# A change to a kernel

A Trainium2 kernel in raw Bass. Each change is traced through the code before it is run; then its result is given, and at the end why.

## The inputs

From the reference program:

~~~python
D_MODEL = 1024
BATCH = 1
SEQ = 256
DEPTH = 1
A_HEADS = 8
A_HEAD_DIM = 64
A_WIDTH = A_HEADS * A_HEAD_DIM
IDX_HEADS = 4
IDX_DIM = 64
TOPK_MAX = 256
B_HEADS = 8
B_NOPE_DIM = 64
B_ROPE_DIM = 32
B_QK_DIM = B_NOPE_DIM + B_ROPE_DIM
B_V_DIM = 64
B_WIDTH = B_HEADS * B_V_DIM
Q_LORA = 256
KV_LORA = 128
ROPE_THETA = 10000.0
REL_BUCKETS = 32
REL_MAX_DIST = 128
N_BRANCHES = 2
D_FF = 4 * D_MODEL
Q_BLOCK = 128
EPS = 1e-6
NEG_INF = -1e30
IN_SIZES = (A_WIDTH, A_HEAD_DIM, A_HEAD_DIM, IDX_HEADS * IDX_DIM, IDX_DIM, IDX_HEADS,
            Q_LORA, KV_LORA, B_ROPE_DIM, N_BRANCHES * D_MODEL)
D_IN = sum(IN_SIZES)
DEPTH_2 = 2
N_MIXERS = 2
N_HEADS = 16
HEAD_DIM = 64
ATTN_WIDTH = N_HEADS * HEAD_DIM
A_KV_HEADS = 2
A_WINDOW = 128
B_KV_HEADS = 2
CMP_BLOCK = 32
CMP_STRIDE = 16
CMP_HIDDEN = 256
SEL_BLOCK = 64
SEL_TOPK = 16
SEL_LOCAL = 2
B_WINDOW = 512
REL_MAX_DIST_2 = 1024
D_FF_2 = -(-(8 * D_MODEL) // (3 * 256)) * 256
BLOCK_Q = 128
SEL_QCHUNK = 64
RMS_EPS = 1e-6
def setup_inputs(seed=0):
    out = dict(first_inputs(seed))
    for name, value in second_inputs(seed + 1).items():
        if name != "x":
            out[name + "_2"] = value
    return out
def setup_inputs(seed=0):
    import zlib
    import numpy as np
    out = dict(_drawn_inputs(seed))
    spreads = {}
    factors = {'b_gate': 8.0,
     'q_latent_norm_g': 8.0,
     'kv_latent_norm_g': 8.0,
     'mlp_norm_g': 3.018,
     'attn_norm_2': 3.616,
     'a_b_qkv_2': 4.778,
     'a_sinks_2': 4.181,
     'b_cmp_pos_2': 4.162}
    for name, (base, spread) in spreads.items():
        noise = np.random.default_rng([zlib.crc32(name.encode()), seed]).standard_normal(out[name].shape)
        drawn = base * np.exp(spread * noise) if base else spread * noise
        out[name] = jnp.asarray(drawn.astype(out[name].dtype))
    for name, factor in factors.items():
        out[name] = (out[name] * factor).astype(out[name].dtype)
    return out
~~~

## The kernel

This version passes the check below. Parts that the changes do not touch are left out, as marked.

~~~python
import math
from contextlib import ExitStack
import numpy as np
import concourse.bass as bass
from concourse import mybir
from concourse.alu_op_type import AluOpType as ALU
F32 = mybir.dt.float32
F32R = mybir.dt.float32r
BF16 = mybir.dt.bfloat16
I32 = mybir.dt.int32
ACT = mybir.ActivationFunctionType
AX = mybir.AxisListType
# ... lines 13 to 25 left out
NC = (T - 32) // 16 + 1
# ... lines 27 to 80 left out
def weight_slots():
# ... lines 82 to 130 left out
    for layer in range(2):
        if layer == 1:
# ... lines 133 to 135 left out
            begin("cmp")
# ... lines 137 to 161 left out
def build_program(nc, A, out):
    ctx = ExitStack()
    with ctx:
# ... lines 165 to 198 left out
        biasC = sb("biasC", [P, NT, NC, 16])
# ... lines 200 to 210 left out
        ckh = sb("ckh", [P, 2, NC], F32R)
        ckl = sb("ckl", [P, 2, NC], F32R)
# ... lines 213 to 246 left out
        xch = sb("xch", [P, 2, 16 * 2 * NC], F32R, where=s4)
        xcl = sb("xcl", [P, 2, 16 * 2 * NC], F32R, where=s4)
# ... lines 249 to 291 left out
        c_hid = area(work, 13184, 2, 2, 2 * NC)
        c_v = area(work, 13334, 2, HD)
        gate48 = area(work, 13462, NT, 48)
        c_tmp = area(work, 21888, 3, 4 * 2 * NC)
        y_out = area(work, 0, NT, D)
        xc_raw = area(work, 18304, 2, 16 * 2 * NC)
        rope_tmp = area(work, 16768, 4, MH * MR // 2)
        psum = [ctx.enter_context(nc.psum_tensor(f"bank{i}", [P, 512], F32)) for i in range(8)]
# ... lines 300 to 365 left out
        v_free = sem("ffn_pair_done")
        sq_step = sem("relu_times_root")
        glu_seq = sem("glu_order")
        cx_hi = sem("compressor_in_hi")
        cx_done = sem("compressor_in_done")
        cg = sem("gelu_steps")
        x_pos = sem("compressor_positions_added")
        g48_e = sem("branch_gates_exp_done")
        cg_in = sem("gelu_argument_ready")
        cg_e = sem("gelu_exp_done")
        tab_in = sem("shifted_table_loaded")
        thr_in = sem("thresholds_loaded")
        norm_done_c = sem("latents_normalised")
        stored = sem("out_stored")
        ST = {k: v[1] for k, v in STAGE.items()}
        SL = {k: v[0] for k, v in STAGE.items()}
        N_VEC, N_CONST, N_LATE = 12, 9, 7
        block = ctx.enter_context(nc.Block())
        def tile_view(ring, n):
            _, kc, _, _, width = TILES[n]
            return ring[n % HL][:, 0:kc * width].rearrange("p (k n) -> p k n", k=kc)
        def raw_view(n):
            s, kc, pitch, c0, width = TILES[n]
            return raw[s % RAW][:, 0:kc * pitch].rearrange("p (k n) -> p k n", k=kc)[:, :, c0:c0 + width]
        last_tile = {}
        for n, t in enumerate(TILES):
            last_tile[t[0]] = n
        def head(buf, h):
            return buf[HD * (h % 2):HD * (h % 2) + HD, h // 2, :]
        UNITS = []
        for t in range(NT):
            UNITS.append(dict(name="mla", t=t, nk=P * (t + 1), scale=MQ ** -0.5, y=4,
                              q=lambda h, t=t: mq[0:MQ, h, P * t:P * t + P],
                              k=lambda h, t=t: mk[0:MQ, h, 0:P * (t + 1)],
                              v=lambda h, c: mv[:, c, h, :],
                              bias=lambda h, t=t: causal[t][:, :]))
        for t in range(NT):
            UNITS.append(dict(name="dsa", t=t, nk=P * (t + 1), scale=HD ** -0.5, y=0,
                              q=lambda h, t=t: head(aq, h)[:, P * t:P * t + P],
                              k=lambda h, t=t: ak[HD * (h % 2):HD * (h % 2) + HD, 0:P * (t + 1)],
                              v=lambda h, c: av[:, c, :],
                              bias=lambda h, t=t: bias1[t][:, h, :]))
        for g in range(2):
            for t in range(NT):
                UNITS.append(dict(name="swa", t=t, nk=P * (t + 1), scale=HD ** -0.5, y=4 * g, sink=g,
                                  q=lambda h, t=t, g=g: qs[:, 8 * g + h, P * t:P * t + P],
                                  k=lambda h, t=t, g=g: (kh[:, 0, g, 0:P * (t + 1)], kl[:, 0, g, 0:P * (t + 1)]),
                                  v=lambda h, c, g=g: v2[:, 0, c, HD * g:HD * g + HD],
                                  bias=lambda h, t=t, g=g: bias2[:, 8 * g + h, P * (1 - t):T]))
        for g in range(2):
            for w in range(2):
                for t in range(NT):
                    u = dict(name=("slc", "win")[w], t=t, nk=P * (t + 1), scale=HD ** -0.5, branch=1 + w, g=g,
                             q=lambda h, t=t, g=g: qs[:, 8 * g + h, P * t:P * t + P],
                             k=lambda h, t=t, g=g, w=w: (kh[:, w, g, 0:P * (t + 1)], kl[:, w, g, 0:P * (t + 1)]),
                             v=lambda h, c, g=g, w=w: v2[:, w, c, HD * g:HD * g + HD],
                             bias=lambda h, t=t, g=g: bias2[:, 8 * g + h, P * (1 - t):T])
                    u["first"] = w == 0
                    UNITS.append(u)
        for g in range(2):
# ... lines 426 to 432 stand in the diff
        FIRST_UNIT = {"one": 0, "swa": 4, "nsa": 8}
# ... lines 434 to 441 stand in the diff
                return s_full(u, k)[:, :, NC * UNITS[u]["g"]:NC * UNITS[u]["g"] + NC]
            return s_full(u, k)
        def t_out(u, k):
            C, rows = (UNITS[u]["nk"] + P - 1) // P, min(P, UNITS[u]["nk"])
            return psum[T_BANK + k % 2][0:rows, 0:2 * C * P].rearrange("p (j c q) -> p j c q", j=2, c=C)
        EVA = (["ak", "iq0", "tables0", "tables1", "biasC", "iq1", "ik", "cq0", "cq1", "ckv", "krT", "aq0", "aq1", "aq2", "aq3",
                "uq00", "uq01", "uq10", "uq11", "qT0", "qT1", "qT2", "qT3"]
               + ["svT", "vslcT", "g48T", "vwinT", "kcmp", "vcmp", "craw0", "craw1", "chid", "xo0", "xo2"])
        EVD = ["cols", "oh_up", "av", "iw", "kr", "ukv00", "ukv01", "ukv10", "ukv11", "kT0", "kT1", "kT2", "kT3",
               "sq0", "sq1", "sq2", "sq3", "sk", "sq4", "sv", "sq5", "sq6", "sq7",
               "nq0", "nq1", "nq2", "nq3", "kslc", "kwin", "vslc", "nq4", "vwin", "g48", "nq5", "nq6", "nq7",
               "ck", "cv", "xo1", "xo3"]
        ev = {n: (ev_act, i + 1) for i, n in enumerate(EVA)} | {n: (ev_dve, i + 1) for i, n in enumerate(EVD)}
        NORM = {}
        for i, n in enumerate(["attn", "mlp", "mid", "attn2_0", "ffn2_0", "attn2_1", "ffn2_1", "final"]):
            NORM[n] = i
        PAIR = {n: i for i, n in enumerate(n for n in NORM if n != "mid")}
        SUM_OF = {"mlp": "out", "mid": "ff2", "ffn2_0": "wo0", "attn2_1": "down0", "ffn2_1": "wo1", "final": "down1"}
        SUMMED = list(SUM_OF)
        SQ_AT, _n = {}, 0
        BY_POOL = {name: 4 if name in ("ffn2_0", "ffn2_1") else 7 for name in SUMMED}
        for name in NORM:
            SQ_AT[name] = _n
            _n += KC - BY_POOL[name] if name in SUMMED else 4
        SUM_AT, _n = {}, 0
        for name in SUMMED:
            SUM_AT[name] = _n
            _n += BY_POOL[name] + 1
        VARW = [(n, {"cq": 256, "ckv": 128}.get(n, D)) for n in
                ["attn", "cq", "ckv", "mlp", "mid", "attn2_0", "ffn2_0", "attn2_1", "ffn2_1", "final"]]
        LATE = {"mlp": "out", "ffn2_0": "wo0", "ffn2_1": "wo1"}
        LATE_OF = {v: k for k, v in LATE.items()}
        H_AT, ND_AT, _n, _m = {}, {}, 0, 0
        for name in PAIR:
            H_AT[name], ND_AT[name] = _n, _m
            _n += 8 if name in LATE else 4
            _m += 0 if name in LATE else 4
        FF_NORM = {"ff1": "mlp", "gu0": "ffn2_0", "gu1": "ffn2_1"}
        NORM_G = {"attn": COL["attn_norm_g"], "mlp": COL["mlp_norm_g"], "attn2_0": COL["attn_norm_2"],
                  "ffn2_0": COL["ffn_norm_2"], "attn2_1": COL["attn_norm_2"] + 8, "ffn2_1": COL["ffn_norm_2"] + 8}
        LAST_HALF = {"out": 0, "wo0": KC, "wo1": KC}
        RES = {"out": 1, "ff2": 2, "mid": 3, "wo0": 4, "down0": 5, "wo1": 6, "down1": 7}
        CHUNK0 = {"ff1": 0, "gu0": FF1 // P, "gu1": FF1 // P + FF2 // P}
        GLU0 = {"gu0": 3, "gu1": 3 + 3 * (FF2 // P)}
        LOOP = {"ff1": (8, 3, 1, 1024), "ff2": (8, 3, 1, 256), "gu0": (8, 5, 0, 512), "gu1": (8, 5, 0, 512),
                "down0": (4, 3, 1, 256), "down1": (4, 3, 1, 256)}
        def norm_var_bank(i):
            return 2 + i % 2
        def x_ready(pe_or, name, fc):
            pe_or.wait_ge(x_done, 8 * RES[name] + fc + 1)
        fills = [0] * 8
        filled = {}
        @block.tensor
        def _(pe):
            released = {}
            def open_bank(b, reader):
                if b in released:
                    pe.wait_ge(*released[b])
                released[b] = reader
            def close_bank(mm, name, b):
# ... lines 502 to 589 left out
            for j in range(2):
# ... lines 591 to 593 left out
                if j == 0:
# ... lines 595 to 604 left out
                    for t in range(NT):
                        for c in range(NC):
                            at = P * t - 16 * c + 225
                            for i in range(3):
                                mm = pe.matmul(psum[4][:, 16 * (NC * t + c):16 * (NC * t + c) + 16],
# ... lines 610 to 619 left out
            for t in range(NT):
                nk = P * (t + 1)
                for e in range(2):
                    b = 4 + 2 * t + e
                    open_bank(b, (relu_idx, 2 * t + e + 1))
                    for j in range(2):
                        mm = pe.matmul(psum[b][:, nk * j:nk * j + nk], iq[64 * e:64 * e + 64, j, P * t:P * t + P],
                                       ik[64 * e:64 * e + 64, 0:nk], start=True, stop=True)
# ... lines 628 to 695 left out
            def scores(u):
                U = UNITS[u]
                for k in range(4):
                    open_bank(S_BANK + k, (s_seen, 4 * u + k + 1))
# ... lines 700 to 706 left out
                    close_bank(mm, f"S{u}{k}", S_BANK + k)
            def transposes(u, groups=(0, 1, 2, 3)):
                U = UNITS[u]
                rows = min(P, U["nk"])
                for k in groups:
                    pe.wait_ge(p_ready, 4 * u + k + 1)
                    open_bank(T_BANK + k % 2, (pt_ready, 4 * u + k + 1))
                    o = t_out(u, k)
                    for j in range(2):
                        for c in range(o.shape[2]):
                            h = PAIRS[k] + 2 * j
                            mm = pe.transpose(o[:, j, c, :], s_buf[u % 2][:, h, rows * c:rows * c + rows], ident[:, :])
                    close_bank(mm, f"T{u}{k}", T_BANK + k % 2)
            def values(u):
                U = UNITS[u]
                rows, C = min(P, U["nk"]), (U["nk"] + P - 1) // P
# ... lines 723 to 731 left out
            def rows_to_columns(u):
                i = Y_UNITS.index(u)
                if "branch" in UNITS[u]:
# ... lines 735 to 737 left out
                src = y_acc[UNITS[u]["g"]][UNITS[u]["t"]] if "branch" in UNITS[u] else y_tok
# ... lines 739 to 832 left out
            for layer in range(2):
# ... lines 834 to 885 left out
                else:
# ... lines 887 to 913 left out
                    def compressor(i):
                        kv, j = i // 4, i % 4
                        m = ST["cmp"] + i
# ... lines 917 to 920 left out
                        wh, wl = tile_view(w_hi, m), tile_view(w_lo, m)
                        for k in range(4):
                            jp = 4 * j + k
                            at = slice(2 * NC * jp, 2 * NC * (jp + 1))
                            mm = mm3(half(0)[0:2 * NC, :], xch[:, kv, at], xcl[:, kv, at],
                                     wh[:, k, :], wl[:, k, :], jp == 0, jp == 15)
                        mm.then_inc(tiles_done, 1)
                    transposes(10, (0, 1))
                    pe.wait_ge(*ev["nq7"])
                    scores(12)
                    transposes(10, (2, 3))
                    pe.wait_ge(*ev["vwin"])
                    values(10)
                    projected(14, 0, "vcmp")
                    transposes(11, (0, 1))
                    scores(13)
                    transposes(11, (2, 3))
                    values(11)
                    for i in range(3):
                        compressor(i)
                    transposes(12, (0, 1))
                    compressor(3)
                    transposes(12, (2, 3))
                    scores(14)
                    values(12)
                    compressor(4)
                    transposes(13, (0, 1))
                    compressor(5)
                    transposes(13, (2, 3))
                    scores(15)
                    values(13)
                    compressor(6)
                    compressor(7)
                    transposes(14, (0, 1))
                    pe.wait_ge(*ev["craw1"])
                    open_bank(0, ev["chid"])
                    for kv in range(2):
                        for f in range(2):
                            at = 2 * NC * (2 * kv + f)
                            mm = pe.transpose(psum[0][:, at:at + 2 * NC], craw[0:2 * NC, kv, P * f:P * f + P],
                                              ident[0:2 * NC, 0:2 * NC])
                    close_bank(mm, "chid", 0)
                    transposes(14, (2, 3))
                    values(14)
                    transposes(15, (0, 1))
                    pe.wait_ge(cg, 1)
                    pe.wait_ge(late_in, 16 * N_LATE)
                    open_bank(0, ev["ck"])
                    for f in range(2):
                        mm = pe.matmul(half(0)[0:HD, 0:2 * NC], cw2[:, 0, f, :], c_hid[:, 0, f, :], start=(f == 0), stop=(f == 1))
                    close_bank(mm, "ck", 0)
                    open_bank(2, ev["cv"])
                    for g in range(2):
                        for f in range(2):
                            mm = pe.matmul(half(2)[0:NC, HD * g:HD * g + HD], c_hid[:, 1, f, NC * g:NC * g + NC],
                                           cw2[:, 1, f, :], start=(f == 0), stop=(f == 1))
                    close_bank(mm, "cv", 2)
                    transposes(15, (2, 3))
                    values(15)
# ... lines 980 to 991 stand in the diff
                    rows_to_columns(17)
                    transposes(18, (2, 3))
                    values(18)
                    first_half(0, 2)
                    transposes(19, (0, 1))
                    first_half(1, 3)
                    rows_to_columns(18)
                    transposes(19, (2, 3))
                    first_half(2, 4)
                    values(19)
                    for fc in range(3, 7):
                        first_half(fc, 2 + fc % 3)
                    rows_to_columns(19)
                    first_half(7, 3)
                square_projection(f"wo{layer}", yh, yl, lambda k: (y_done, 8 + 4 * layer))
                main_variance(f"ffn2_{layer}")
                for b in range(2):
                    pe.wait_ge(*released[b])
                name = f"gu{layer}"
                stage_loop(name, lambda i, n0, more: up_tiles(i, n0, more, name))
                up_tiles(5, ST[name] + 40, 0, name, 4)
                name = f"down{layer}"
                stage_loop(name, lambda i, n0, more: down_tiles(i, n0, more, name))
                for b in range(2):
                    released[b] = (x_done, 8 * RES[name] + 7 + b)
            main_variance("final")
            for b in (0, 2, 1, 3):
                pe.wait_ge(norm_done, ND_AT["final"] + 2 + 2 * (b % 2))
                open_bank(4 + b, ev[f"xo{b}"])
                for k in range(4):
                    mm = pe.transpose(psum[4 + b][:, P * k:P * k + P],
                                      bigc[:, 4 * (b % 2) + k, P * (b // 2):P * (b // 2) + P], ident[:, :])
                close_bank(mm, f"xo{b}", 4 + b)
        @block.scalar
        def _(act):
            ordered = [0]
            next_hi = [0]
            def step(ins):
                ordered[0] += 1
                ins.then_inc(act_seq, 1)
            def settled():
                act.wait_ge(act_seq, ordered[0])
            def split_high(n, turn=0, more=0):
                slot = TILES[n][0]
                act.wait_ge(raw_full[slot % RAW], 32 * (slot // RAW + 1) + turn)
                if n >= HL:
                    act.wait_ge(tiles_done, n - HL + 1 + more)
                act.activation(tile_view(w_hi, n), raw_view(n), ACT.Copy).then_inc(hi_done, 1)
            def prefetch(n):
                while next_hi[0] <= min(n, len(TILES) - 1):
                    split_high(next_hi[0])
                    next_hi[0] += 1
            def tile(n):
                prefetch(n + 3)
                act.wait_ge(tiles_done, n + 1)
            def half(b, j=0):
                return psum[b][:, T * j:T * j + T]
            act.dma_start(ident[:, :], A["c_ident"]).then_inc(ident_in, 16)
            loads = [(rows_b[:, :], A["b_cmp_pos_2"][0].rearrange("v (j a) d -> (v j) (a d)", a=2))]
# ... lines 1051 to 1105 left out
            for j in range(2):
                tile(n + 1 + j)
                act.activation(iq[:, j, :], half(5 + j), ACT.Copy).then_inc(ev_act, 1)
                if j == 0:
# ... lines 1110 to 1113 left out
                    act.activation(biasC[:, :, :, :], psum[4][:, 0:NT * NC * 16].rearrange("p (t c h) -> p t c h", t=NT, c=NC),
# ... lines 1115 to 1121 left out
            for t in range(NT):
                nk = P * (t + 1)
                for e in range(2):
                    act.wait_ge(*filled[f"dots{t}{e}"])
                    act.activation(relu_d[t][:, e:e + 3:2, :],
                                   psum[4 + 2 * t + e][:, 0:2 * nk].rearrange("p (j s) -> p j s", j=2),
# ... lines 1128 to 1184 left out
            def exps(u, k):
                U = UNITS[u]
                act.wait_ge(s_seen, 4 * u + k + 1)
                for j in range(2):
                    h = PAIRS[k] + 2 * j
                    s = s_buf[u % 2][:, h, 0:U["nk"]]
# ... lines 1191 to 1196 left out
            def take_transposed(u, k):
                if k == 0 and u:
                    act.wait_ge(*filled[f"V{u - 1}"])
                act.wait_ge(*filled[f"T{u}{k}"])
                o = t_out(u, k)
                h = PAIRS[k]
                act.activation(PT[0:o.shape[0], h:h + 3:2, 0:o.shape[2], :], o, ACT.Copy).then_inc(pt_ready, 1)
# ... lines 1204 to 1221 left out
            def take_columns(u):
                U = UNITS[u]
# ... lines 1224 to 1247 left out
            def up_tiles(i, n0, turn, more, name, count=8):
                for j in range(count):
# ... lines 1250 to 1266 left out
                    act.activation(hidh[:, bass.ds(local, 1), :], v_buf[:, (j if name == "ff1" else j // 2) % 2, :].unsqueeze(1),
# ... lines 1268 to 1292 left out
            for layer in range(2):
# ... lines 1294 to 1362 left out
                else:
                    for j in range(4):
                        query_high(n + j, j, j % 2)
                    def keys_high(m, w, b):
                        tile(m)
                        for g in range(2):
                            both_halves(lambda o: kh[o, w, g, :], psum[b][HD * g:HD * g + HD, 0:T]).then_inc(q_hi, 1)
                    def compressor_rows(m, kv):
                        tile(m)
                        for g in range(2):
                            for a in range(2):
                                src = psum[0][HD * g:HD * g + HD, a:a + 1]
                                src = bass.AP(tensor=src.tensor, offset=src.offset, ap=[src.ap[0], [2, 16], [16, NC]])
                                dst = xc_raw[HD * a:HD * a + HD, kv, :].rearrange("p (j g c) -> p j g c", j=16, g=2)
                                ins = act.activation(dst[:, :, g, :], src, ACT.Copy)
                        ins.then_inc(ev_act, 1)
                    def compressor_high(kv):
                        act.wait_ge(x_pos, kv + 1)
                        act.activation(xch[:, kv, :], xc_raw[:, kv, :], ACT.Copy).then_inc(cx_hi, 1)
                    def compressed_rows(kv):
                        act.wait_ge(tiles_done, ST["cmp"] + 4 * kv + 4)
                        act.activation(craw[0:2 * NC, kv, :], half(0)[0:2 * NC, :], ACT.Copy).then_inc(ev_act, 1)
                    def exps_behind(u, *groups):
                        for k in groups:
                            exps(u, k)
                    keys_high(n + 4, 0, 6)
                    tile(n + 5)
                    act.activation(vT[:, 0, :], psum[7][:, 0:T], ACT.Copy).then_inc(ev_act, 1)
                    tile(n + 6)
                    act.activation(vT[0:48, 2, :], psum[0][0:48, 0:T], ACT.Copy).then_inc(ev_act, 1)
                    keys_high(n + 7, 1, 1)
                    tile(n + 8)
                    act.activation(vT[:, 1, :], psum[0][:, 0:T], ACT.Copy).then_inc(ev_act, 1)
                    exps_behind(8, 0, 1)
                    query_high(n + 9, 4, 0)
                    exps_behind(8, 2, 3)
                    act.wait_ge(*filled["g48"])
                    act.activation(gate48[:, :, :], psum[1][:, 0:96].rearrange("p (t n) -> p t n", t=NT), ACT.Exp,
                                   scale=-1.0).then_inc(g48_e, 1)
                    take_transposed(8, 0)
                    take_transposed(8, 1)
                    exps_behind(9, 0)
                    query_high(n + 10, 5, 0)
                    take_transposed(8, 2)
                    take_transposed(8, 3)
                    exps_behind(9, 1, 2)
                    query_high(n + 11, 6, 0)
                    exps_behind(9, 3)
                    take_transposed(9, 0)
                    take_transposed(9, 1)
                    exps_behind(10, 0)
                    query_high(n + 12, 7, 0)
                    take_transposed(9, 2)
                    take_transposed(9, 3)
                    exps_behind(10, 1, 2, 3)
                    compressor_rows(n + 13, 0)
                    take_transposed(10, 0)
                    take_transposed(10, 1)
                    exps_behind(11, 0)
                    take_transposed(10, 2)
                    take_transposed(10, 3)
                    exps_behind(11, 1)
# ... lines 1425 to 1433 stand in the diff
                    exps_behind(12, 1, 2)
                    compressor_high(1)
                    exps_behind(12, 3)
                    prefetch(n + 20)
                    take_transposed(12, 0)
                    take_transposed(12, 1)
                    prefetch(n + 21)
                    exps_behind(13, 0)
                    take_transposed(12, 2)
                    take_transposed(12, 3)
                    compressed_rows(0)
                    prefetch(n + 22)
                    exps_behind(13, 1, 2, 3)
                    prefetch(n + 23)
                    take_transposed(13, 0)
                    take_transposed(13, 1)
                    exps_behind(14, 0)
                    take_transposed(13, 2)
                    take_transposed(13, 3)
                    exps_behind(14, 1, 2, 3)
                    prefetch(n + 24)
                    compressed_rows(1)
                    take_transposed(14, 0)
                    take_transposed(14, 1)
                    act.wait_ge(*filled["chid"])
                    act.activation(c_hid[:, :, :, :], psum[0][:, 0:8 * NC].rearrange("p (v f c) -> p v f c", v=2, f=2),
                                   ACT.Copy).then_inc(ev_act, 1)
                    exps_behind(15, 0)
                    take_transposed(14, 2)
                    take_transposed(14, 3)
# ... lines 1464 to 1470 stand in the diff
                    for i in range(2):
                        ins = act.activation(ckh[HD * i:HD * i + HD, :, :], half(0)[0:HD, 0:2 * NC].rearrange("p (g c) -> p g c", g=2),
                                             ACT.Copy)
                    ins.then_inc(q_hi, 1)
# ... lines 1475 to 1487 stand in the diff
                    take_columns(17)
                    take_transposed(18, 2)
                    take_transposed(18, 3)
                    exps_behind(19, 1, 2, 3)
                    prefetch(ST["wo1"] + 4)
                    take_transposed(19, 0)
                    take_transposed(19, 1)
                    prefetch(ST["wo1"] + 5)
                    take_columns(18)
                    take_transposed(19, 2)
                    take_transposed(19, 3)
                    prefetch(ST["wo1"] + 10)
                    take_columns(19)
                prefetch(ST[f"wo{layer}"] + LAST_HALF[f"wo{layer}"] + 3)
                late_norm(f"ffn2_{layer}")
                name = f"gu{layer}"
                act.preload_act_table_set("sigmoid_and_others")
                stage_loop(name, lambda i, n0, turn, more: up_tiles(i, n0, turn, more, name))
                up_tiles(5, ST[name] + 40, 0, 0, name, 4)
                stage_loop(f"down{layer}", only_splits(4))
            norm("final", 8 * RES["down1"])
            for b in (0, 2):
                act.wait_ge(*filled[f"xo{b}"])
                act.activation(y_out[:, b // 2, 0:512], psum[4 + b][:, :], ACT.Copy).then_inc(ev_act, 1)
        @block.vector
        def _(dve):
            ordered = [0]
            next_lo = [0]
            def step(ins):
                ordered[0] += 1
                ins.then_inc(dve_seq, 1)
            def settled():
                dve.wait_ge(dve_seq, ordered[0])
            def split_low(n, more=0):
                dve.wait_ge(hi_done, n + 1 + more)
                dve.tensor_tensor(tile_view(w_lo, n), raw_view(n), tile_view(w_hi, n).bitcast(F32), ALU.subtract)\
                   .then_inc(lo_done, 1)
            def prefetch(n):
                while next_lo[0] <= min(n, len(TILES) - 1):
                    split_low(next_lo[0])
                    next_lo[0] += 1
            def tile(n):
                prefetch(n + 3)
                dve.wait_ge(tiles_done, n + 1)
            def half(b, j=0):
                return psum[b][:, T * j:T * j + T]
            def small(ap, shape):
                return ap.broadcast_to(shape)
            dve.memset(rtmp[:, 0:1], 0.0).then_inc(v_done, 2)
            dve.memset(rtmp[:, 1:2], 0.0).then_inc(glu_seq, 3)
            dve.memset(t33[NB:NB + 1, :], NEG).then_inc(neg_row, 1)
            for b in range(4):
                dve.wait_ge(*filled[f"xT{b}"])
                dve.tensor_copy(x[:, 2 * b:2 * b + 2, :], psum[4 + b][:, :].rearrange("p (k t) -> p k t", k=2)).then_inc(x_done, 2)
            dve.wait_ge(*filled["cols"])
            dve.tensor_copy(cols[:, :], psum[0][:, 0:NVEC + 32]).then_inc(ev_dve, 1)
            dve.wait_ge(*ev["cols"])
            VARN = {n: i + 1 for i, n in enumerate(["attn", "cq", "ckv", "mlp", "mid", "attn2_0", "ffn2_0", "attn2_1", "ffn2_1", "final"])}
            def root(name, width):
# ... lines 1547 to 1633 left out
            def index_score(t):
                nk = P * (t + 1)
                dve.wait_ge(relu_idx, 2 * t + 2)
                acc = causal[t][:, 0:nk]
                for h in range(4):
                    step(dve.scalar_tensor_tensor(out=score[t][:, 0:nk], in0=relu_d[t][:, h, 0:nk], scalar=iw[:, t, h:h + 1],
                                                  in1=acc, op0=ALU.mult, op1=ALU.add))
                    settled()
                    acc = score[t][:, 0:nk]
            def take_largest(t, first, last):
                nk = P * (t + 1)
                for r in range(first, last):
                    src = score[t] if r == 0 else picked[t]
                    step(dve.max(max8[:, :], src[:, 0:nk]))
                    settled()
                    step(dve.match_replace(out=picked[t][:, 0:nk], in_to_replace=max8[:, :], in_values=src[:, 0:nk],
                                           imm_value=LOW2))
                    settled()
            def mask_bias(t):
                nk = P * (t + 1)
                step(dve.tensor_tensor(picked[t][:, 0:nk], picked[t][:, 0:nk], score[t][:, 0:nk], ALU.is_equal))
                settled()
                step(dve.scalar_tensor_tensor(out=picked[t][:, 0:nk], in0=picked[t][:, 0:nk], scalar=NEG, in1=causal[t][:, 0:nk],
# ... lines 1657 to 1659 left out
                step(dve.tensor_tensor(bias1[t][:, :, :], bias1[t][:, :, :],
                                       picked[t][:, 0:nk].unsqueeze(1).broadcast_to([P, HU, nk]), ALU.add))
# ... lines 1662 to 1761 left out
            def soften(u):
                U = UNITS[u]
                nk = U["nk"]
                for k in range(4):
# ... lines 1766 to 1768 left out
                    for j in range(2):
                        h = PAIRS[k] + 2 * j
                        h8 = 8 * U["sink"] + h if "sink" in U else None
                        ins = dve.tensor_tensor_reduce(out=s_buf[u % 2][:, h, 0:nk], in0=s_out(u, k)[:, j, :], in1=U["bias"](h),
# ... lines 1773 to 1782 left out
            def finish(u):
                U = UNITS[u]
# ... lines 1785 to 1810 left out
            def y_low(u):
                U = UNITS[u]
# ... lines 1813 to 1925 left out
            def ff2_tiles(i, n0, more):
                for j in range(8):
                    split_low_ahead(n0 + j, more)
                for f in range(2):
                    dve.wait_ge(tiles_done, n0 + 7 + f + more)
                    xf = x[:, bass.ds(2 * i + f, 1), :]
                    dve.tensor_tensor(xf, half(f).unsqueeze(1), xf, ALU.add).then_inc(x_done, 1)
            def down_tiles(i, n0, more):
                for f in range(2):
# ... lines 1935 to 1937 left out
                    xf = x[:, bass.ds(2 * i + f, 1), :]
# ... lines 1939 to 1946 left out
            for layer in range(2):
# ... lines 1948 to 2018 left out
                else:
                    def compressor_positions(kv):
# ... lines 2021 to 2023 left out
                        dve.tensor_tensor(xr, xr, cols[:, c0:c0 + 16].unsqueeze(2).broadcast_to([P, 16, 2 * NC]), ALU.add)\
# ... lines 2025 to 2041 left out
                    dve.wait_ge(bias2_in, 32 * P // COPIES)
                    soften(8)
                    query_low(n + 9, 4, 0, 18 + 12)
                    values_in_rows(1, 6)
                    soften(9)
                    dve.wait_ge(g48_e, 1)
                    step(dve.tensor_scalar(gate48[:, :, :], gate48[:, :, :], 1.0, None, ALU.add))
                    settled()
                    dve.reciprocal(gate48[:, :, :], gate48[:, :, :]).then_inc(ev_dve, 1)
                    dve.wait_ge(*ev["g48"])
                    query_low(n + 10, 5, 0, 18 + 14)
                    soften(10)
                    finish(8)
                    query_low(n + 11, 6, 0, 18 + 16)
                    query_low(n + 12, 7, 0, 18 + 18)
                    soften(11)
                    finish(9)
                    prefetch(n + 16)
                    soften(12)
                    compressor_positions(0)
                    finish(10)
                    compressor_low(0)
                    prefetch(n + 17)
                    soften(13)
                    compressor_positions(1)
                    finish(11)
                    prefetch(n + 18)
                    compressor_low(1)
                    prefetch(n + 20)
                    prefetch(n + 21)
                    soften(14)
                    finish(12)
                    prefetch(n + 23)
                    soften(15)
                    finish(13)
                    prefetch(n + 24)
                    dve.wait_ge(*ev["chid"])
                    ch4 = c_hid[:, :, :, :].rearrange("p a b c -> p (a b c)")
                    ct = [c_tmp[:, i, :] for i in range(3)]
                    step(dve.tensor_tensor(ct[2], ch4, ch4, ALU.mult))
                    settled()
                    step(dve.tensor_scalar(ct[2], ct[2], 0.044715, 1.0, ALU.mult, ALU.add))
                    settled()
                    step(dve.tensor_tensor(ct[0], ct[2], ch4, ALU.mult))
                    settled()
                    dve.tensor_scalar(ct[0], ct[0], -50.0, None, ALU.max).then_inc(cg_in, 1)
                    dve.wait_ge(cg_e, 1)
                    step(dve.tensor_scalar(ct[1], ct[1], 1.0, None, ALU.add))
                    settled()
                    step(dve.reciprocal(ct[1], ct[1]))
                    settled()
                    dve.tensor_tensor(ch4, ch4, ct[1], ALU.mult).then_inc(cg, 1)
                    finish(14)
                    dve.wait_ge(q_hi, 18 + 21)
                    for i in range(2):
                        ins = dve.tensor_tensor(ckl[HD * i:HD * i + HD, :, :], half(0)[0:HD, 0:2 * NC].rearrange("p (g c) -> p g c", g=2),
                                                ckh[0:HD, :, :].bitcast(F32), ALU.subtract)
                        if i == 0:
                            step(ins)
                    ins.then_inc(ev_dve, 1)
                    dve.wait_ge(*filled["cv"])
                    dve.tensor_copy(c_v[0:NC, :, :], half(2)[0:NC, 0:2 * HD].rearrange("p (g d) -> p g d", g=2)).then_inc(ev_dve, 1)
                    prefetch(n + 26)
                    finish(15)
                    soften(16)
                    soften(17)
                    soften(18)
                    finish(16)
                    soften(19)
                    y_low(16)
                    finish(17)
                    y_low(17)
                    finish(18)
                    add_half(0, 2)
                    add_half(1, 3)
                    y_low(18)
                    add_half(2, 4)
                    finish(19)
                    for fc in range(3, 7):
                        add_half(fc, 2 + fc % 3)
                    y_low(19)
                    add_half(7, 3)
                square_projection(f"wo{layer}", COL["a_b_o_2"] if layer == 0 else None)
                root(f"ffn2_{layer}", D)
                prefetch(ST[f"gu{layer}"] + 2)
                name = f"gu{layer}"
                stage_loop(name, lambda i, n0, more: up_tiles(i, n0, more, name))
                up_tiles(5, ST[name] + 40, 0, name, 4)
                stage_loop(f"down{layer}", down_tiles)
            norm("final", COL["final_norm_2"])
            for b in (1, 3):
                dve.wait_ge(*filled[f"xo{b}"])
                dve.tensor_copy(y_out[:, b // 2, 512 * (b % 2):512 * (b % 2) + 512], psum[4 + b][:, :]).then_inc(ev_dve, 1)
        @block.gpsimd
        def _(pool):
            pool.memset(eps[:, :], EPS).then_inc(eps_in, 1)
            pool.memset(ones[:, :], 1.0).then_inc(pool_ready, 1)
            pos = A["positions"]
            pool.dma_start(pos_i[:, 0:T], pos.broadcast_to([P, T])).then_inc(pos_loaded, 16)
            for i in range(4):
                pool.dma_start(pos_i[NB * i:NB * i + NB, T:T + 64], pos[0:1, 64 * i:64 * i + 64].broadcast_to([NB, 64]))\
                    .then_inc(pos_loaded, 16)
            pool.dma_start(pos_i[:, T + 64:T + 64 + NT], pos[0, :].rearrange("(t p) -> p t", p=P),
                         allow_slow_non_contiguous=True).then_inc(pos_loaded, 16)
            pool.dma_start(inv_freq[:, :], A["c_inv_freq"].broadcast_to([P, MR // 2])).then_inc(pos_loaded, 16)
            pool.dma_start(thr[:, :], A["c_thr"]).then_inc(thr_in, 16)
            pool.wait_ge(pool_ready, 1)
            pool.memset(tab4[:, 1, :], 0.0).then_inc(pool_seq, 1)
            pool.wait_ge(pool_seq, 1)
            for i in range(4):
                pool.dma_start(tab4[NB * i + 1:NB * i + NB, 1, :], A["rel_bias"][0:NB - 1, :]).then_inc(tab_in, 16)
            loads = [(oh[0:NB + 1, 0, :], A["c_oh_window"]), (oh[0:NB + 1, 1, :], A["c_oh_full"]),
                     (oh[0:NB + 1, 2, :], A["c_oh_up"]), (t33[0:NB, :], A["rel_table_2"]), (diag4[:, :], A["c_diag4"])]
            for i in range(4):
                loads.append((tab4[NB * i:NB * i + NB, 0, :], A["rel_bias"]))
            assert len(loads) == N_CONST
            for dst, src in loads:
                pool.dma_start(dst, src).then_inc(consts, 16)
            loads = [(causal[0][:, :], A["c_causal"][0:P, 0:P]), (causal[1][:, :], A["c_causal"][P:T, :]),
                     (row_valid[:, :], A["c_row_valid"]),
                     (sinks[:, :], A["a_sinks_2"][0:1, :].broadcast_to([P, 16])),
                     (bv_row[:, :], A["a_b_qkv_2"][0:1, 1152:1280].broadcast_to([P, P])),
                     (cw2[:, 0, :, :], A["b_cmp_w2_2"][0, 0].rearrange("(f p) n -> p f n", p=P)),
                     (cw2[:, 1, :, :], A["b_cmp_w2_2"][0, 1].rearrange("(f p) n -> p f n", p=P))]
            assert len(loads) == N_LATE
            for dst, src in loads:
                pool.dma_start(dst, src).then_inc(late_in, 16)
            pool.wait_ge(tab_in, 64)
# ... lines 2170 to 2175 left out
            def load_bias(w):
                each = P // COPIES
                for b in range(each):
                    src = bass.AP(tensor=tables.tensor, offset=tables.offset + w * 16 * COPIES * SPAN + 2 * P - b,
                                  ap=[[SPAN - each, COPIES], [COPIES * SPAN, 16], [1, T]])
                    pool.dma_start(bias2[b:P:each, :, :], src).then_inc(bias2_in, 16)
            def hidden_low(i, name, count, c0=None):
                for j in range(count):
# ... lines 2184 to 2186 left out
                    pool.tensor_tensor(hidl[:, bass.ds(local, 1), :], v_buf[:, j % 2, :].unsqueeze(1),
                                       hidh[:, bass.ds(local, 1), :].bitcast(F32), ALU.subtract).then_inc(v_free, 1)
# ... lines 2189 to 2197 left out
            def sum_squares(name):
# ... lines 2199 to 2209 left out
                if stage in LOOP:
                    with pool.Fori(0, count) as i:
                        chunk(i, bass.ds(i, 1))
# ... lines 2213 to 2226 left out
        def _(sp):
# ... lines 2228 to 2234 left out
            def load_slot(s, more=0, cols_more=0, turn=0):
# ... lines 2236 to 2239 left out
                for name, layer, k0, k, c0, c, dk, dc in loads:
                    sp.dma_start(view[:, dk:dk + k, dc:dc + c], weight(name, layer)[:, k0:k0 + k, bass.ds(c0 + cols_more, c)])\
# ... lines 2242 to 2277 left out
~~~

## The check

Each version is built for the chip and then run in the instruction-level simulator with its race detector on. The run must end, and the outputs must be finite and agree with the reference within bounds. A version can fail by a data race, a semaphore race, a deadlock, NaN or inf, wrong values, a read of memory that it has not written, or a refusal by the build. The simulator fills memory that was never written with NaN and refuses most reads of bytes that still belong to an earlier tile.

## Change 1, to the kernel above

~~~diff
--- before.py
+++ after.py
@@ -426,7 +426,7 @@
             for t in range(NT):
                 UNITS.append(dict(name="cmp", t=t, nk=NC, scale=HD ** -0.5, branch=0, g=g, first=False, y=4 * g,
                                   q=lambda h, t=t, g=g: qs[:, 8 * g + h, P * t:P * t + P],
-                                  k=lambda h: (ckh[:, :, :], ckl[:, :, :]),
+                                  k=lambda h: (repeated(ckh), repeated(ckl)),
                                   v=lambda h, c, g=g: c_v[0:NC, g, :],
                                   bias=lambda h, t=t, g=g: biasC[:, t, :, 8 * g + h]))
         Y_UNITS = [n for n, u in enumerate(UNITS) if "y" in u]
@@ -434,8 +434,14 @@
         LAST_UNIT = {"one": 3, "swa": 7, "nsa": 19}
         PAIRS = [0, 1, 4, 5]
         S_BANK, T_BANK, V_BANK, Y_BANK = 2, 6, 1, 0
+        C_TIMES = 8
+        def repeated(keys):
+            a = keys[:, :, :]
+            return bass.AP(tensor=a.tensor, offset=a.offset, ap=[a.ap[0], [0, C_TIMES], [1, 2 * NC]])
         def s_full(u, k):
-            nk = 2 * NC if UNITS[u]["name"] == "cmp" else UNITS[u]["nk"]
+            if UNITS[u]["name"] == "cmp":
+                return psum[S_BANK + k][:, :].rearrange("p (j s) -> p j s", j=2)[:, :, 0:2 * NC * C_TIMES]
+            nk = UNITS[u]["nk"]
             return psum[S_BANK + k][:, 0:2 * nk].rearrange("p (j s) -> p j s", j=2)
         def s_out(u, k):
             if UNITS[u]["name"] == "cmp":
@@ -980,12 +986,14 @@
                     pe.wait_ge(*ev["ck"])
                     scores(16)
                     scores(17)
-                    transposes(16)
+                    transposes(16, (0, 1))
                     scores(18)
+                    transposes(16, (2, 3))
                     pe.wait_ge(*ev["cv"])
                     values(16)
-                    transposes(17)
+                    transposes(17, (0, 1))
                     scores(19)
+                    transposes(17, (2, 3))
                     rows_to_columns(16)
                     values(17)
                     transposes(18, (0, 1))
@@ -1425,9 +1433,9 @@
                     compressor_high(0)
                     exps_behind(11, 2, 3)
                     compressor_rows(n + 14, 1)
-                    prefetch(n + 18)
                     take_transposed(11, 0)
                     take_transposed(11, 1)
+                    prefetch(n + 18)
                     exps_behind(12, 0)
                     take_transposed(11, 2)
                     take_transposed(11, 3)
@@ -1464,7 +1472,6 @@
                     act.wait_ge(cg_in, 1)
                     act.activation(c_tmp[:, 1, :], c_tmp[:, 0, :], ACT.Exp, scale=-2.0 * math.sqrt(2.0 / math.pi)).then_inc(cg_e, 1)
                     exps_behind(15, 1, 2, 3)
-                    prefetch(n + 26)
                     take_transposed(15, 0)
                     take_transposed(15, 1)
                     act.wait_ge(*filled["ck"])
@@ -1475,13 +1482,20 @@
                     take_transposed(15, 2)
                     take_transposed(15, 3)
                     exps_behind(16, 0, 1, 2, 3)
-                    for k in range(4):
-                        take_transposed(16, k)
-                        exps_behind(17, k)
-                    for k in range(4):
-                        take_transposed(17, k)
-                        exps_behind(18, k)
+                    prefetch(n + 26)
+                    take_transposed(16, 0)
+                    take_transposed(16, 1)
+                    exps_behind(17, 0, 1)
+                    take_transposed(16, 2)
+                    take_transposed(16, 3)
+                    exps_behind(17, 2, 3)
+                    take_transposed(17, 0)
+                    take_transposed(17, 1)
+                    exps_behind(18, 0, 1)
+                    take_transposed(17, 2)
+                    take_transposed(17, 3)
                     take_columns(16)
+                    exps_behind(18, 2, 3)
                     take_transposed(18, 0)
                     take_transposed(18, 1)
                     exps_behind(19, 0)
~~~

### Trace

1. Hunks in order.
   - Hunk 1: the `cmp` units' `k` becomes `(repeated(ckh), repeated(ckl))`, the moving operand of scores 16 to 19.
   - Hunk 2: adds `C_TIMES = 8` and `repeated`; `s_full` for `cmp` now spans more of banks 2 to 5.
   - Hunk 3 (TensorE): splits `transposes(16)` and `transposes(17)` into halves around `scores(18)` and `scores(19)`; banks 6, 7 and 2 to 5.
   - Hunk 4 (ScalarE): `prefetch(n + 18)` moves behind `take_transposed(11, 0)` and `(11, 1)`; `hi_done`.
   - Hunk 5 (ScalarE): removes `prefetch(n + 26)` before `take_transposed(15, 0)`.
   - Hunk 6 (ScalarE): puts `prefetch(n + 26)` after `exps_behind(16, 0, 1, 2, 3)`, and regroups the takes and exps of units 16 to 18; `s_seen`, `p_ready`, `pt_ready`, `hi_done`.
   - VectorE's stream is not edited.

2. Shapes of hunks 1 and 2. `NC = (T - 32) // 16 + 1` with T = 256 gives 15, so 2·NC = 30 and 8·30 = 240. The bank of 512 fp32 is viewed as j = 2 by s = 256 and cut to 240: columns 0–239 for j = 0 and 256–495 for j = 1. Each output stays in one 2 KiB bank, and 240 is under the 512-column limit.

3. Is the repeated operand legal? `ckh` is `[P, 2, NC]`, so a partition row holds 30 contiguous elements. `[a.ap[0], [0, 8], [1, 30]]` keeps dim 0 as the partition step, and the later dims stay within the row: largest offset 29. The Trainium skill's SBUF page wants partitions from dim 0 alone, which holds here. It is a read, so naming an element more than once does no harm. Element order is copy-major, so columns 0–29 hold group 0 then group 1, as before. The matmul call itself (lines 700 to 706) is left out.

4. Does the reader still select the right scores? `s_out` for `cmp` returns `s_full(u, k)[:, :, NC * UNITS[u]["g"]:NC * UNITS[u]["g"] + NC]`: columns 0–14 or 15–29 of each j, the first copy. For j = 1 that begins at column 256, where the writer also places it, since both go through `s_full`. These values do not change.

5. Does the wider bank footprint meet another user? Bank 2 also holds `cv`, at columns 0 to 127. `open_bank(2, ev["cv"])` records the VectorE copy as the release, and `scores(16)` opens bank 2 through `open_bank(S_BANK + k, ...)`, so it waits for that copy. Bank release is per bank, so the width makes no difference.

6. Hunk 3, run by hand. `transposes(16, (0, 1))` waits `p_ready` ≥ 65 and 66, then fills banks 6 and 7. `scores(18)` opens banks 2 to 5 after `s_seen` 69 to 72, from unit 17. `transposes(16, (2, 3))` reopens banks 6 and 7 after `pt_ready` 65 and 66, from `take_transposed(16, 0)` and `(16, 1)`. In the new ScalarE order those two takes come before any exps of unit 17, and unit 17's exps need only unit 17's scores. No loop arises from this hunk alone, given that scores 16 and 17 get softened.

7. Hunk 4: can moving `prefetch(n + 18)` starve someone? `compressor_rows(n + 14, 1)` calls `tile(n + 14)`, which prefetches to n+17. VectorE reaches `prefetch(n + 18)` only after `soften(13)`, `compressor_positions(1)` and `finish(11)`. ScalarE reaches it after two takes of unit 11, which need `T11` groups 0 and 1 and `V10`. TensorE does `values(10)`, `projected(14, 0, "vcmp")`, `transposes(11, (0, 1))` in that order, none of which needs tile n+18. The first consumers of n+18 are later `compressor` calls. This move is safe.

8. Hunks 5 and 6: who needs tile n+26's high part, and when? VectorE's printed order after the GELU chain is: `finish(14)`, the `ckl` subtractions, the `c_v` copy, `prefetch(n + 26)`, `finish(15)`, `soften(16)`. Its previous call is `prefetch(n + 24)`, so `next_lo` is n+25 and this call runs `split_low(n + 25)` then `split_low(n + 26)`. Each begins with `dve.wait_ge(hi_done, n + 1 + more)`; with absolute tile numbers the two waits are for n+26 and n+27 high splits.

9. Who raises `hi_done`? Only the ScalarE `split_high`, through `.then_inc(hi_done, 1)`, one per tile in order. Its earlier printed calls end with `prefetch(n + 24)`, after `exps_behind(14, 1, 2, 3)`; at that point `hi_done` = n+25. `tile()` calls reach n+17 at most. `compressed_rows` waits on `tiles_done` directly and prefetches nothing. The stretch from there to the new call is fully printed between the diff and the listing: `compressed_rows(1)`, takes of 14, `c_hid`, the first exps of 15, takes of 14, the `cg_in` wait and the `c_tmp` Exp, exps of 15, takes of 15, `ckh`, takes of 15, exps of 16. None splits a tile. The shared `n` is the same base on both engines: `query_high(n + 9, 4, 0)` pairs with `query_low(n + 9, 4, 0, ...)`, and `len(TILES)` does not cap it, since wo1, gu1 and down1 tiles follow.

10. What does ScalarE need before its new `prefetch(n + 26)`? `exps_behind(16, 0, 1, 2, 3)` calls `exps(16, 0)`, which begins `act.wait_ge(s_seen, 4 * u + k + 1)`, that is `s_seen` ≥ 65. Units 0 to 15 supply 4·16 = 64. The increment line of `soften` is among the lines left out, but the score banks' only printed reader is `soften`, which takes `s_out(u, k)`, and `open_bank(S_BANK + k, (s_seen, 4 * u + k + 1))` uses `s_seen` as that reader's release. So value 65 comes from `soften(16)`, k = 0.

11. The loop closes. ScalarE at `exps(16, 0)` waits for VectorE's `soften(16)`. VectorE stands earlier, at `split_low(n + 25)` in `prefetch(n + 26)`, waiting for `hi_done` = n+26. That value comes only from ScalarE's `prefetch(n + 26)`, which sits behind `exps(16, 0)`. Each engine's stream is taken in program order, so neither passes its wait. Before the change the ScalarE call sat after `exps_behind(15, 1, 2, 3)`, which needs only `soften(15)`, and that precedes VectorE's `prefetch(n + 26)`.

12. Can another engine break it? TensorE issues `scores(16)` and `scores(17)` after `ev["ck"]`, then stops at `p_ready` ≥ 65, which comes from ScalarE's unit 16 exps. GpSimd and Sync raise neither `hi_done` nor, by step 10, `s_seen`. Timing plays no part: the cycle holds on every schedule.

13. Remaining places. `take_columns(16)` now precedes `exps_behind(18, 2, 3)`; TensorE runs `rows_to_columns(16)` after `transposes(17, (2, 3))`, which needs takes 17,0 and 17,1 only. Parts of `take_columns`, `finish` and `soften` are left out, so the unseen `s_buf` waits stay unjudged, but these places come after the stop.

14. Weighing: operand shape, bank width and the transposes split raise no fault met earlier. The moved `prefetch(n + 26)` makes a two-engine cycle through `hi_done` and `s_seen` that is certain and is reached before any unit 16 value is used. The forecast is a deadlock in layer 1, with ScalarE at `s_seen` ≥ 65 and VectorE at `hi_done`.

Verdict before the run: it deadlocks (chance of passing: 3 in 100).

### Result

The version deadlocked.

~~~text
DeadlockException: Deadlock detected!
simulate(): machine quiescent with 55 timeline(s) still parked — deadlock:
  core 0 I-10409: parked on SemWait { wait: SyncWait { sync_type: semaphore, id: 110, ant_name: Some("tile_hi_done"), wait_mode: sem_ge_imm, wait_value: Some(224), wait_reg: None }, receive_overhead_ns: 7 }
  core 0 I-11219: parked on SemWait { wait: SyncWait { sync_type: semaphore, id: 126, ant_name: Some("x_chunk_done"), wait_mode: sem_ge_imm, wait_value: Some(49), wait_reg: None }, receive_overhead_ns: 35 }
  core 0 I-11813: parked on SemWait { wait: SyncWait { sync_type: semaphore, id: 111, ant_name: Some("tile_lo_done"), wait_mode: sem_ge_imm, wait_value: Some(225), wait_reg: None }, receive_overhead_ns: 0 }
  core 0 I-5576: parked on SemWait { wait: SyncWait { sync_type: semaphore, id: 154, ant_name: Some("biased_scores_and_row_max"), wait_mode: sem_ge_imm, wait_value: Some(65), wait_reg: None }, receive_overhead_ns: 29 }
[cut]
~~~

## Trying a fix

Step 11 found it: `s_seen` at 65 is ScalarE in `exps(16, 0)`, and `tile_hi_done` at 224 is VectorE's n + 26 in `split_low(n + 25)`. This repair raises `hi_done` before `exps_behind(16, 0, 1, 2, 3)`; the call can still follow unit 15's takes.

~~~diff
--- before.py
+++ after.py
@@ -1482,6 +1482,6 @@
                     take_transposed(15, 2)
                     take_transposed(15, 3)
+                    prefetch(n + 26)
                     exps_behind(16, 0, 1, 2, 3)
-                    prefetch(n + 26)
                     take_transposed(16, 0)
                     take_transposed(16, 1)
~~~

ScalarE reaches the two splits after `ckh` and unit 15's takes, none of which needs VectorE past `prefetch(n + 26)`. VectorE then gets to `soften(16)`, and `s_seen` passes 64. The splits may wait for `tiles_done`, which the compressors have likely raised by then. The stop hid the regrouped takes of units 16 to 18 and the repeated operand's values; traced through printed lines, both hold. Left-out waits keep a small risk. Chance of passing: 91 in 100.

The patched version passed the check.

The pass confirms that the cycle is gone, and the patched version was not run on a chip. The patch cures the fault; it gives up only the splits' place behind unit 16's exps. The call's old place, before unit 15's takes, would serve too. "is VectorE's n + 26" is likely, since `n` is unprinted. "is ScalarE in `exps(16, 0)`" is inferred too: the message names no engine, and by the printed code TensorE in `scores(17)` waits for the same 65. "both hold" overstates: parts of `soften` and `finish` are left out. No hunk was tested alone.

## Why change 1 failed

An engine takes its stream in order, so a split may not stand behind a wait whose count comes from work that the split's consumer does later. Before the change ScalarE's `prefetch(n + 26)` came right after `exps_behind(15, 1, 2, 3)`, whose scores VectorE softens before its own `prefetch(n + 26)`. The debugging page of the Trainium skill lists an unsatisfiable set of semaphore waits as a cause of hangs, so a chip would hang too (not run).

The trace in hindsight. The forecast was right. Steps 8 to 11 decided it, by following `hi_done` and `s_seen` round the two engines.

Step 12 is false where it says that TensorE issues `scores(16)` and `scores(17)`, "then stops at `p_ready` ≥ 65". `scores(17)` reopens the banks of `scores(16)`, whose first release is `(s_seen, 4 * u + k + 1)` = 65, so TensorE stops inside `scores(17)`.

Step 13 is false: "needs takes 17,0 and 17,1 only". `transposes(17, (2, 3))` also waits for `p_ready` 71 and 72.

Step 10 is false where it calls `soften` the score banks' "only printed reader": VectorE's `c_v` copy reads bank 2, as step 5 says. `soften` is the printed reader of the scores themselves.

None of these touches the cycle. Step 4's claim about the writer and step 10's source of `s_seen` rest on left-out lines. The patched version's pass, which keeps the repeated operand and the split transposes, supports both in the simulator.

To carry over. When a tile split is moved behind other work on one engine, check every wait it now stands behind against the order of the engine that consumes the split: the value waited for must not come after that consumer's own wait for the same split.
